# A change to a kernel

A Trainium2 kernel in Tile for eight cores. Each change is traced through the code before it is run; then its result is given, and at the end why.

## The inputs

From the reference program:

~~~python
D_MODEL = 1024
BATCH = 1
SEQ = 1024
DEPTH = 2
DEC_BATCH = 1
DEC_SEQ = 512
PAST_LEN = 128
GRID_W = 64
Q_BLOCK = 128
EPS = 1e-6
ROPE_THETA = 10000.0
NEG_INF = -1e30
A_HEADS = 8
A_HEAD_DIM = 64
DILATED_CONFIGS = ((128, 1), (512, 4), (2048, 16))
MLA_HEADS = 8
MLA_Q_RANK = 256
MLA_KV_RANK = 128
MLA_NOPE_DIM = 64
MLA_ROPE_DIM = 32
MLA_V_DIM = 64
C_HEADS = 16
C_KV_HEADS = 4
C_HEAD_DIM = 64
A_WIDTH = A_HEADS * A_HEAD_DIM
B_WIDTH = MLA_HEADS * MLA_V_DIM
AB_WIDTH = A_WIDTH + B_WIDTH
SPLIT_AB = list(np.cumsum([A_WIDTH, A_WIDTH, A_WIDTH, MLA_Q_RANK, MLA_KV_RANK, MLA_ROPE_DIM]))
IN_AB = 3 * A_WIDTH + MLA_Q_RANK + MLA_KV_RANK + MLA_ROPE_DIM + AB_WIDTH
C_WIDTH = C_HEADS * C_HEAD_DIM
C_KV_WIDTH = C_KV_HEADS * C_HEAD_DIM
SPLIT_C = list(np.cumsum([C_WIDTH, C_KV_WIDTH, C_KV_WIDTH]))
IN_C = C_WIDTH + 2 * C_KV_WIDTH + C_WIDTH
N_EVEN_LAYERS = (DEPTH + 1) // 2
N_ODD_LAYERS = DEPTH // 2
kernel_name = "hybrid_dilated_mla_axial_gqa_encoder"
def setup_float32(seed: int = 0) -> dict:
    key = jax.random.key(0)
    ks = jax.random.split(key, 16)
    def w(k, shape, fan_in):
        return jax.random.normal(k, shape, jnp.float32) * (fan_in ** -0.5)
    def gain(k, shape):
        return 1.0 + 0.05 * jax.random.normal(k, shape, jnp.float32)
    return {
        "x_prompt": jax.random.normal(ks[0], (BATCH, SEQ, D_MODEL), jnp.float32),
        "x_sample": jax.random.normal(ks[1], (DEC_BATCH, DEC_SEQ, D_MODEL), jnp.float32),
        "norm_pre": gain(ks[2], (DEPTH, D_MODEL)),
        "norm_post": gain(ks[3], (DEPTH, D_MODEL)),
        "w_in_ab": w(ks[4], (N_EVEN_LAYERS, D_MODEL, IN_AB), D_MODEL),
        "mla_q_norm": gain(ks[5], (N_EVEN_LAYERS, MLA_Q_RANK)),
        "w_uq": w(ks[6], (N_EVEN_LAYERS, MLA_Q_RANK, MLA_HEADS * (MLA_NOPE_DIM + MLA_ROPE_DIM)), MLA_Q_RANK),
        "mla_kv_norm": gain(ks[7], (N_EVEN_LAYERS, MLA_KV_RANK)),
        "w_ukv": w(ks[8], (N_EVEN_LAYERS, MLA_KV_RANK, MLA_HEADS * (MLA_NOPE_DIM + MLA_V_DIM)), MLA_KV_RANK),
        "w_out_ab": w(ks[9], (N_EVEN_LAYERS, AB_WIDTH, D_MODEL), AB_WIDTH),
        "w_in_c": w(ks[10], (N_ODD_LAYERS, D_MODEL, IN_C), D_MODEL),
        "c_q_norm": gain(ks[11], (N_ODD_LAYERS, C_HEAD_DIM)),
        "c_k_norm": gain(ks[12], (N_ODD_LAYERS, C_HEAD_DIM)),
        "w_out_c": w(ks[13], (N_ODD_LAYERS, C_WIDTH, D_MODEL), C_WIDTH),
    }
def setup_float32(seed=0):
    import zlib
    import numpy as np
    out = dict(_drawn_inputs(seed))
    spreads = {}
    factors = {'mla_q_norm': 3.33}
    for name, (base, spread) in spreads.items():
        noise = np.random.default_rng([zlib.crc32(name.encode()), seed]).standard_normal(out[name].shape)
        drawn = base * np.exp(spread * noise) if base else spread * noise
        out[name] = __import__('jax').numpy.asarray(drawn.astype(out[name].dtype))
    for name, factor in factors.items():
        out[name] = (out[name] * factor).astype(out[name].dtype)
    return out
def setup_inputs():
    return {k: jnp.asarray(v).astype(jnp.bfloat16) for k, v in setup_float32(0).items()}
~~~

## The kernel

This version passes the check below. Parts that the changes do not touch are left out, as marked.

~~~python
import contextlib
import numpy as np
import concourse.bass as bass
import concourse.tile as tile
from concourse import mybir
F32, BF16, F16, I32 = mybir.dt.float32, mybir.dt.bfloat16, mybir.dt.float16, mybir.dt.int32
AF = mybir.ActivationFunctionType
ALU = mybir.AluOpType
AX = mybir.AxisListType
GROUPS = [list(range(8))]
EPS = 1e-6
SHARD = ("core_a", "core_b", "hbm")
TOK = ((0, 128), (128, 64))
WARM = 10
def input_shard_spec():
    return {
        "x_prompt": (None, SHARD, None),
        "x_sample": (None, SHARD, None),
    }
def _tables():
    fr = 10000.0 ** (-np.arange(16) / 16.0)
    rope = np.zeros((8, 128, 576), np.float32)
# ... lines 23 to 40 left out
        cs, sn = np.cos(ang), np.sin(ang)
# ... lines 42 to 44 left out
        ks = (64 * (p // 16) + p % 16)[:, None] + 16 * np.arange(4)[None]
        ds = ks[:, :, None] - (64 * c + np.arange(64))[None, None]
        d = np.abs(np.concatenate([dp.reshape(128, 1024), ds.reshape(128, 256)], 1))
        mult = (d <= 64).astype(int) + ((d % 4 == 0) & (d <= 256)) + (d % 16 == 0)
# ... lines 49 to 52 left out
class Net:
    def __init__(self, tc, ins, outs, safe):
        self.tc, self.nc, self.ins, self.outs, self.safe = tc, tc.nc, ins, outs, safe
        self.n = 0
        self.par = 0
    def nm(self, s):
        self.n += 1
        return f"{'f' if self.safe else 'k'}{s}_{self.n}"
    def sb(self, shape, dt, tag, bufs=1):
        return self.pool.tile(shape, dt, name=self.nm(tag), tag=tag, bufs=bufs)
    def pb(self, shape=(128, 512), dt=F32):
        return self.psum.tile(list(shape), dt, name=self.nm("b"), tag="b", bufs=4)
    def ps(self):
        return self.psum.tile([128, 1024], F32, name=self.nm("s"), tag="s", bufs=2)
    def acopy(self, out, in_, scale=None):
        if scale is None:
            self.nc.scalar.copy(out, in_)
        else:
            self.nc.scalar.activation(out, in_, AF.Copy, scale=scale)
    def vcopy(self, out, in_, scale=None):
        if scale is None:
            self.nc.vector.tensor_copy(out, in_)
        else:
            self.nc.vector.tensor_scalar(out, in_, scale, None, op0=ALU.mult)
    def filler(self, n):
        z = self.ps()
        for i in range(2 * n):
            self.mm(z[:, 0:256], self.zlhs, self.zrhs)
    def mm(self, out, lhsT, rhs, start=True, stop=True):
        self.nc.tensor.matmul(out, lhsT=lhsT, rhs=rhs, start=start, stop=stop)
    def rstd(self, ms, n, eps=EPS):
        nc = self.nc
        rows = ms.shape[0]
        t = self.sb([rows, n], F32, f"rs_t{n}", 2)
        r = self.sb([rows, n], F32, f"rs_r{n}", 4)
        nc.vector.tensor_scalar(t[:], ms, eps, None, op0=ALU.add)
        nc.gpsimd.tensor_tensor(out=r[:], in0=t[:], in1=self.neghalf[:rows, :n], op=ALU.pow)
        return r
    def regroup(self, out, in_):
        self.nc.gpsimd.tensor_copy(
            out.rearrange("p j (r i) -> p j r i", r=8), in_.rearrange("p r (j i) -> p j r i", j=4)
        )
    @contextlib.contextmanager
    def exchange(self, outs, stream=None):
        with self.tc.collective(
            replica_groups=GROUPS, shared_outs=outs, sems=len(outs), stream=self.nm(stream) if stream else None
        ) as cc:
            i = iter(range(len(outs)))
            def send(out, in_, pattern="R p f -> S p R f"):
                k = next(i)
                inc = cc.remote_dma_broadcast_einops(out, in_, remote_sem=cc.sems[k], repeat=pattern)
                sent = cc.last_trigger
                cc.wait_inc(cc.sems[k], inc, acquire=[out])
                return sent
            yield send
    def after(self, dma, trigger):
        self.tc.add_manual_dep(
            dma.ins, trigger.ins.name,
            mybir.DependencyInfo(mybir.DependencyClass.Sync, mybir.DependencyReason.DATA), reason="send first",
        )
    def expo(self, S, groups, nk, nq, scale=1.0, bias=None):
        nc = self.nc
        P = self.sb([128, 1024], BF16, "P", 3 if self.safe else 4)
        if not self.safe:
            if bias is None:
                nc.scalar.activation(P[:], S[:], AF.Exp, scale=scale)
            else:
                h, o, w, zc = bias
                nc.scalar.activation(P[:], S[:], AF.Exp, scale=scale, accum_out=self.zraw[:, zc : zc + 1])
                pv = P[:].rearrange("p (g k) -> p g k", g=groups)
                nc.vector.tensor_tensor(out=pv, in0=pv, in1=self.E[:, h : h + groups, o : o + w], op=ALU.mult)
            return P
        sb = self.sb([128, 1024], F32, "safe_s", 1)
        nc.vector.tensor_scalar(sb[:], S[:], scale, None, op0=ALU.mult)
        if bias is not None:
            h, o, w, zc = bias
            for g in range(groups):
                b = self.sb([128, 1024], F32, "safe_b", 1)
                nc.vector.scalar_tensor_tensor(
                    b[:, :w], in0=self.dist[:, 0, o : o + w], scalar=float(2.0 ** -(h + g + 1)),
                    in1=self.dist[:, 2, o : o + w], op0=ALU.mult, op1=ALU.add,
                )
                v = sb[:, g * w : (g + 1) * w]
                nc.vector.tensor_tensor(out=v, in0=v, in1=b[:, :w], op=ALU.add)
        for g in range(groups):
            v = sb[:, g * nk * nq : (g + 1) * nk * nq].rearrange("p (k q) -> p k q", k=nk)
# ... lines 139 to 146 left out
            mb = self.pb()
            nc.tensor.matmul(mb[:, :nq], lhsT=self.ones32[:nq, :], rhs=dg[:], start=True, stop=True)
            mbs = self.sb([128, nq], F32, "safe_mb", 1)
            nc.vector.tensor_copy(mbs[:], mb[:, :nq])
# ... lines 151 to 153 left out
        nc.scalar.activation(P[:], sb[:], AF.Exp)
        return P
    def normalize(self, o, z, out, zsave=None, gate=None):
        nc = self.nc
        rows, h = z.shape[0], z.shape[1]
        rz = self.sb([rows, h], F32, "rz", 4)
        nc.vector.reciprocal(rz[:], z)
        if gate is not None:
            nc.vector.tensor_scalar(rz[:], rz[:], gate[0], None, op0=ALU.mult)
        nc.vector.tensor_tensor(
            out=out, in0=o, in1=rz[:].unsqueeze(2).to_broadcast([rows, h, 64]), op=ALU.mult
        )
        if gate is not None:
            nc.vector.tensor_tensor(out=out, in0=out, in1=gate[1], op=ALU.mult)
        if zsave is not None:
            nc.vector.tensor_copy(zsave, z)
    def attend(self, units, hooks={}):
        wait = []
        for u, (score, ex, weighted) in enumerate(units):
            S = self.ps()
            score(S)
            P = self.expo(S, **ex)
            if u in hooks:
                hooks[u]()
            wait.append((weighted, P))
            if len(wait) > 2:
                f, p = wait.pop(0)
                f(p)
        for f, p in wait:
            f(p)
    def prompt_units(self, heads, kT, q, v, dst, scale, zs, bias=False, gate=None):
        st = {}
        def unit(i, h):
            def score(S):
                for R in range(8):
                    self.mm(S[:, R * 128 : R * 128 + 128], kT(h, R), q(h))
            def weighted(P):
                if i == 0:
                    st["o"] = self.pb((128, len(heads), 65))
                o = st["o"]
                for R in range(8):
                    self.mm(o[:, i, :], P[:, R * 128 : R * 128 + 128], v(h, R), R == 0, R == 7)
                if i == len(heads) - 1:
                    self.normalize(o[:, :, 0:64], o[:, :, 64], dst, zs, gate)
            ex = dict(groups=1, nk=8, nq=128, scale=scale, bias=(h, 0, 1024, h) if bias else None)
            return score, ex, weighted
        return [unit(i, h) for i, h in enumerate(heads)]
    def sample_unit(self, heads, kT, q, v, dst, scale, zs, bias=None, gate=None):
        def score(S):
            for i, h in enumerate(heads):
                for j in range(4):
                    self.mm(S[:, (i * 4 + j) * 64 : (i * 4 + j) * 64 + 64], kT(h, j), q(h))
        def weighted(P):
            o = self.pb((128, 4, 65))
            for i, h in enumerate(heads):
                for j in range(4):
                    self.mm(o[:64, i, :], P[:, (i * 4 + j) * 64 : (i * 4 + j) * 64 + 64], v(h, j), j == 0, j == 3)
            self.normalize(o[:64, :, 0:64], o[:64, :, 64], dst, zs, gate)
        ex = dict(groups=4, nk=4, nq=64, scale=scale, bias=bias and (heads[0], 1024, 256, bias))
        return score, ex, weighted
    def out_mm(self, yT, w, t, halves=(0, 1), wide=True, ks=range(8), ys=None):
        o, n = TOK[t]
        if ys is None:
            s = self.ps() if wide else None
            ys = [s[:, half * 512 : half * 512 + 512] if wide else self.pb()[:] for half in halves]
        for y, half in zip(ys, halves):
            for k in ks:
                self.mm(y[:n, :], yT[:, k, o : o + n], w[:, k, half * 512 : half * 512 + 512], k == 0, k == 7)
        return ys
    def out_norm(self, ys, gpost, xs, t, msx=None, mid=None):
        nc = self.nc
        n = TOK[t][1]
        ss = self.sb([n, 2], F32, f"oss{t}")
        tts = []
        for half in range(2):
            jk = self.sb([128, 512], BF16, "jk")
            nc.scalar.activation(
                jk[:n, :], ys[half][:n, :], AF.Square, scale=1024.0 ** -0.5, accum_out=ss[:, half : half + 1]
            )
            tt = self.sb([128, 512], BF16, "th", 2)
            nc.vector.tensor_tensor(
                out=tt[:n, :], in0=ys[half][:n, :], in1=gpost[:n, half * 512 : half * 512 + 512], op=ALU.mult
            )
            tts.append(tt)
        ms = self.sb([n, 1], F32, f"oms{t}")
        nc.vector.scalar_tensor_tensor(ms[:], in0=ss[:, 0:1], scalar=EPS, in1=ss[:, 1:2], op0=ALU.add, op1=ALU.add)
        r = self.sb([n, 1], F32, f"orr{t}")
        nc.gpsimd.tensor_tensor(out=r[:], in0=ms[:], in1=self.neghalf[:n, 0:1], op=ALU.pow)
        if mid is not None:
            mid()
        for half in range(2):
            cs = slice(half * 512, half * 512 + 512)
            nc.vector.scalar_tensor_tensor(
                xs[t][:, cs], in0=tts[half][:n, :], scalar=r[:, 0:1], in1=xs[t][:, cs], op0=ALU.mult, op1=ALU.add
            )
            if msx is not None:
                jk = self.sb([128, 512], BF16, "jk")
                nc.scalar.activation(
                    jk[:n, :], xs[t][:, cs], AF.Square, scale=1024.0 ** -0.5, accum_out=msx[:, half : half + 1]
                )
    def run(self, tabs, flag_out=None):
        engines = {
            mybir.EngineType.PE, mybir.EngineType.Activation, mybir.EngineType.DVE, mybir.EngineType.Pool,
            mybir.EngineType.SP,
        }
        with self.tc.manual_schedule(engines=engines):
            self.body(tabs, flag_out)
    def body(self, tabs, flag_out):
        nc, tc, ins = self.nc, self.tc, self.ins
        rope_d, dist_d = tabs
        sb, mm = self.sb, self.mm
        wab, wc = ins["w_in_ab"][0], ins["w_in_c"][0]
        xs = [sb([128, 1024], BF16, "xp"), sb([64, 1024], BF16, "xs")]
        nc.sync.dma_start(out=xs[0][:], in_=ins["x_prompt"][0])
        nc.sync.dma_start(out=xs[1][:], in_=ins["x_sample"][0])
        def wslab(w, ap, c0, c1, after=None):
            d = nc.sync.dma_start(out=w, in_=ap.rearrange("(k p) c -> p k c", p=128)[:, :, c0:c1])
            if after is not None:
                self.after(d, after)
        def gload(eng, dst, src):
            eng.dma_start(out=dst, in_=src.rearrange("(k p) -> p k", p=128), allow_slow_non_contiguous=True)
        gcol = sb([128, 4, 8], BF16, "gcol")
        warm = sb([128, 1], F32, "warm")
# ... lines 277 to 285 left out
        pid = nc.sync.partition_id()
        rope = sb([128, 576], F32, "rope")
        nc.sync.dma_start(out=rope[:], in_=rope_d[bass.ds(pid, 1)].rearrange("c p f -> p (c f)"))
        self.dist = sb([128, 3, 1280], F16, "dist") if self.safe else sb([128, 2, 1280], F16, "gMk")
        nd = 3 if self.safe else 2
# ... lines 291 to 345 left out
        for t, (o, n) in enumerate(TOK):
            ss = sb([n, 1], F32, f"hss{t}")
            h = sb([n, 1024], BF16, f"xn{t}")
            nc.scalar.activation(h[:], xs[t][:], AF.Square, scale=1024.0 ** -0.5, accum_out=ss[:])
            rr.append(self.rstd(ss[:], 1))
            xn.append(h)
        nc.gpsimd.memset(wgk[:, :, 64:128], 0.0)
        nc.scalar.copy(gc32[:, 2, 0:3], gcol[:, 2, 0:3])
        self.acopy(wgk[:, :, 0:64], wukv[:, :, 0:64], gc32[:, 2, 2:3])
        self.acopy(wg[:], wukv[:, :, 64:128], gc32[:, 2, 2:3])
        tps = []
        for t, (o, n) in enumerate(TOK):
# ... lines 358 to 364 left out
        def bias_exp(*hs):
            for h in hs:
                if not self.safe:
                    nc.scalar.activation(self.E[:, h, :], self.dist[:, 0, :], AF.Exp, scale=float(2.0 ** -(h + 1)))
        def bias_mult(*hs):
            for h in hs:
                if not self.safe:
                    nc.vector.tensor_tensor(out=self.E[:, h, :], in0=self.E[:, h, :], in1=self.dist[:, 1, :], op=ALU.mult)
# ... lines 373 to 383 left out
        cqT = sb([128, 2, 192], BF16, "cqT")
        def ka_pair(m, cp):
            kp = self.pb((128, 2, 192))
            for i in range(2):
                for k in range(8):
                    mm(kp[:, i, :], w_ka[:, k, (m + i) * 128 : (m + i + 1) * 128], hT[:, k, :], k == 0, k == 7)
            cp(sendK[:, m * 192 : (m + 2) * 192], kp[:].rearrange("p a b -> p (a b)"))
# ... lines 391 to 394 left out
            jk = sb([128, 512], BF16, "jk")
# ... lines 396 to 417 left out
        def uq_columns(k):
            for d0, s0, n in ((0, 0, 96), (96, 80, 16), (112, 64, 16)):
                self.vcopy(wuqx[:, k, :, d0 : d0 + n], wuqh[:, k, :, s0 : s0 + n], gc32[:, 2, k : k + 1])
# ... lines 421 to 435 left out
        with self.exchange([gR[64:128], gMvf, gMkf, gK[:], gVs[:]]) as send:
# ... lines 437 to 451 left out
            for m in range(0, 8, 2):
# ... lines 453 to 456 left out
                nc.vector.tensor_tensor(
                    out=qmT[:, m : m + 2, :], in0=qp[:], in1=rope[:, 384:576].unsqueeze(1).to_broadcast([128, 2, 192]),
                    op=ALU.mult,
                )
            ka_pair(2, self.acopy)
            bias_exp(3, 4)
            for t, (o, n) in enumerate(TOK):
                vp = self.pb()
                for k in range(8):
                    mm(vp[:n, :], hT[:, k, o : o + n], w_va[:, k, :], k == 0, k == 7)
                dst = sendKv if t == 0 else sendVs[:, 8:16]
                self.acopy(dst[:, :, 0:64], vp[:n, :].rearrange("p (h c) -> p h c", h=8))
            send(gK[:], sendK[:])
            send(
                gVs[:], sendVs[:].rearrange("p h c -> p (h c)").rearrange_multi_partition("(j p) f -> j p f", j=4),
                "R j p f -> S (R p) j f",
            )
        bias_exp(5, 6, 7)
        for R in range(8):
# ... lines 476 to 479 left out
        wslab(w_gate[:], wab, 1952, 2976, sentK)
        w_o0 = sb([128, 8, 1024], BF16, "w16")
        wslab(w_o0[:], ins["w_out_ab"][0], 0, 1024)
        w_kv1 = sb([128, 8, 512], BF16, "w8")
        wslab(w_kv1[:], wc, 1024, 1536)
        gpost = []
        for l in range(2):
            gpost.append(sb([128, 1024], BF16, f"gpost{l}"))
            nc.sync.dma_start(out=gpost[l][:], in_=ins["norm_post"][l].partition_broadcast(128))
        gload(nc.sync, gcol[:, 1, :], ins["norm_pre"][1])
        gqk = sb([128, 2, 64], BF16, "gqk")
# ... lines 491 to 498 left out
        O = [sb([128, 1024], BF16, "xn0"), sb([64, 1024], BF16, "xn1")]
        yT = sb([128, 8, 192], BF16, "sendM")
        gT = sb([128, 8, 192], BF16, "gT")
        mla_scale = 96.0 ** -0.5
        def Oh(t, c0):
            return O[t][:, c0 : c0 + 256].rearrange("p (h c) -> p h c", h=4)
        def qa_pair(m):
            qp = self.pb((128, 2, 192))
            for i in range(2):
                for k in range(8):
                    mm(qp[:, i, :], w_qa[:, k, (m + i) * 128 : (m + i + 1) * 128], hT[:, k, :], k == 0, k == 7)
            v = qTp[:].rearrange("p (m two) q -> p m two q", two=2)
            self.vcopy(v[0:64, m : m + 2, 0, :], qp[0:64], scale=0.125)
            self.vcopy(v[64:128, m : m + 2, 1, :], qp[64:128], scale=0.125)
        def gate_pair(c):
            g = self.pb((128, 2, 192))
            for i in range(2):
                for k in range(8):
                    mm(g[:, i, :], w_gate[:, k, (c + i) * 128 : (c + i + 1) * 128], hT[:, k, :], k == 0, k == 7)
            th = sb([128, 2, 192], F32, "th", 2)[:]
            nc.scalar.activation(th, g[:], AF.Tanh, scale=0.5)
            nc.vector.scalar_tensor_tensor(gT[:, c : c + 2, :], in0=th, scalar=1.0, in1=g[:], op0=ALU.add, op1=ALU.mult)
        heads = [list(range(4 * hg, 4 * hg + 4)) for hg in range(2)]
        units = []
        for hg in range(2):
            units += self.prompt_units(
                heads[hg], lambda h, R: gMk[:, R, h, 0:128], lambda h: qmT[:, h, 0:128],
                lambda h, R: gMv[:, R, h, :], Oh(0, 512 + hg * 256), mla_scale, zall[:, 0, 4 * hg : 4 * hg + 4],
            )
        for hg in range(2):
            units.append(self.sample_unit(
                heads[hg], lambda h, j: gMs[:, h, j, :], lambda h: qmT[:, h, 128:192],
                lambda h, j: gVs[:, j, h * 65 : h * 65 + 65], Oh(1, 512 + hg * 256), mla_scale,
                zall[:64, 1, 4 * hg : 4 * hg + 4],
            ))
        late = []
        for hg in range(2):
            late.append(self.sample_unit(
                heads[hg], lambda h, j: gKk[:, h // 2, j, :], lambda h: qTp[:, h, 128:192],
                lambda h, j: gVs[:, j, 520 + h * 65 : 585 + h * 65], Oh(1, hg * 256), 1.0,
                zall[:64, 1, 8 + 4 * hg : 12 + 4 * hg], bias=8 + hg,
            ))
        for hg in range(2):
            units += self.prompt_units(
                heads[hg], lambda h, R: gK[:, R, (h // 2) * 192 : (h // 2) * 192 + 128], lambda h: qTp[:, h, 0:128],
                lambda h, R: gK[:, R, 768 + h * 65 : 833 + h * 65], Oh(0, hg * 256), 1.0,
                zall[:, 0, 8 + 4 * hg : 12 + 4 * hg], bias=True,
            )
            if hg == 0:
                units += late
        def gated(t, kk):
            o, n = TOK[t]
            tp = self.pb((128, 4, 128), BF16)
            for k in range(4):
                nc.tensor.transpose(tp[:, k, :n], O[t][:, (kk + k) * 128 : (kk + k + 1) * 128], ident[:n, :n])
            nc.vector.scalar_tensor_tensor(
                yT[:, kk : kk + 4, o : o + n], in0=tp[:, :, :n], scalar=0.5, in1=gT[:, kk : kk + 4, o : o + n],
                op0=ALU.mult, op1=ALU.mult,
            )
        hooks = {
            4: lambda: qa_pair(0), 6: lambda: qa_pair(2), 17: lambda: gate_pair(4),
            18: lambda: (gate_pair(6), gated(0, 4), gated(1, 4)), 19: lambda: gate_pair(0),
        }
        self.attend(units, hooks)
        gate_pair(2)
        w_qg = sb([128, 2, 8, 1024], BF16, "gM")
        w_q1, w_gate1 = w_qg[:, 0], w_qg[:, 1]
        wslab(w_q1, wc, 0, 1024)
        wslab(w_gate1, wc, 1536, 2560)
        w_o1 = sb([128, 8, 1024], BF16, "w16" if self.safe else "wE")
        wslab(w_o1[:], ins["w_out_c"][0], 0, 1024)
        x1 = xs
        hT1 = sb([128, 8, 192], BF16, "hT")
        rx, rh = {}, {}
        def transposed(t):
            o, n = TOK[t]
            for kk in range(0, 8, 4):
                tp = self.pb((128, 4, 128), BF16)
                for k in range(4):
                    nc.tensor.transpose(tp[:, k, :n], x1[t][:, (kk + k) * 128 : (kk + k + 1) * 128], ident[:n, :n])
                nc.vector.tensor_tensor(
                    out=hT1[:, kk : kk + 4, o : o + n], in0=tp[:, :, :n],
                    in1=gcol[:, 1, kk : kk + 4].unsqueeze(2).to_broadcast([128, 4, n]), op=ALU.mult,
                )
        def row_scale(t, msx):
            n = TOK[t][1]
            m = sb([n, 1], F32, f"mx{t}")
            nc.vector.scalar_tensor_tensor(m[:], in0=msx[:, 0:1], scalar=EPS, in1=msx[:, 1:2], op0=ALU.add, op1=ALU.add)
            r = sb([n, 1], F32, f"rx{t}")
            nc.gpsimd.tensor_tensor(out=r[:], in0=m[:], in1=self.neghalf[:n, 0:1], op=ALU.pow)
            h = sb([n, 1], F32, f"rh{t}")
            nc.vector.tensor_scalar(h[:], r[:], 0.5, None, op0=ALU.mult)
            rx[t], rh[t] = r, h
        def qk_rope(x, n, H, t, w, out):
            W = H * 64
            self.par = 1 - self.par
            xv = sb([128, 512], F16, ("wuq", "gR")[self.par])
            nc.scalar.activation(xv[:n, :W], x, AF.Copy, scale=rx[t][:, 0:1])
            sq = sb([128, 512], F16, "wgk")
            ms = sb([128, 8], F32, "qms", 2)
            nc.scalar.activation(sq[:n, :W], xv[:n, :W], AF.Square, scale=0.125)
            t1 = sb([128, 512], F16, ("wg", "qt1")[self.par])
            t2 = sb([128, 512], F16, "sendMv")
            nc.vector.tensor_tensor(
                out=t1[:n, :W].rearrange("p (h d) -> p h d", h=H), in0=xv[:n, :W].rearrange("p (h d) -> p h d", h=H),
                in1=AB[:n, t, w, 0, :].unsqueeze(1).to_broadcast([n, H, 64]), op=ALU.mult,
            )
            nc.vector.tensor_reduce(ms[:n, :H], sq[:n, :W].rearrange("p (h d) -> p h d", h=H), axis=AX.X, op=ALU.add)
            r = self.rstd(ms[:n, :H], H)
            xr = xv[:n, :W].rearrange("p (h a b j) -> p h a b j", h=H, a=2, b=2)
            tv = t2[:n, :W].rearrange("p (h a b j) -> p h a b j", h=H, a=2, b=2)
            bv = AB[:n, t, w, 1, :].rearrange("p (a b j) -> p a b j", a=2, b=2)
            for b in range(2):
                nc.vector.tensor_tensor(
                    out=tv[:, :, :, b, :], in0=xr[:, :, :, 1 - b, :],
                    in1=bv[:, :, b, :].unsqueeze(1).to_broadcast([n, H, 2, 16]), op=ALU.mult,
                )
            nc.vector.tensor_tensor(out=t1[:n, :W], in0=t1[:n, :W], in1=t2[:n, :W], op=ALU.add)
            def scaled():
                if H == 4:
                    ov, iv = out.rearrange("p (h d) -> p h d", h=H), t1[:n, :W].rearrange("p (h d) -> p h d", h=H)
                    rv = r[:n, :H].unsqueeze(2).to_broadcast([n, H, 64])
                else:
                    ov = out.rearrange("p (i two d) -> p two i d", two=2, i=4)
                    iv = t1[:n, :].rearrange("p (two i d) -> p two i d", two=2, i=4)
                    rv = r[:n, :].rearrange("p (two i) -> p two i", two=2).unsqueeze(3).to_broadcast([n, 2, 4, 64])
                nc.vector.tensor_tensor(out=ov, in0=iv, in1=rv, op=ALU.mult)
            return scaled
        AB = sb([128, 2, 2, 2, 64], F16, "wukv")
        for t in range(2):
            for w in range(2):
                g = gqk[:, w, :]
                ro = rope[:, 192 * t : 192 * t + 192]
                nc.gpsimd.tensor_tensor(out=AB[:, t, w, 0, :], in0=ro[:, 64:128], in1=g, op=ALU.mult)
                gs = g.rearrange("p (a b j) -> p a b j", a=2, b=2)
                sv = ro[:, 128:192].rearrange("p (a b j) -> p a b j", a=2, b=2)
                dv = AB[:, t, w, 1, :].rearrange("p (a b j) -> p a b j", a=2, b=2)
                for b in range(2):
                    nc.gpsimd.tensor_tensor(out=dv[:, :, b, :], in0=sv[:, :, b, :], in1=gs[:, :, 1 - b, :], op=ALU.mult)
        send1 = sb([128, 648], BF16, "sendK")
        send1s = sb([64, 4, 65], BF16, "sendVs")
        nc.gpsimd.memset(send1[:, 256:520], 1.0)
        nc.gpsimd.memset(send1s[:], 1.0)
        kvs = {}
        def kv_mm(t):
            o, n = TOK[t]
            kp = self.pb()
            for k in range(8):
                mm(kp[:n, :], hT1[:, k, o : o + n], w_kv1[:, k, :], k == 0, k == 7)
            kvs[t] = kp
        def kv_post(t):
            o, n = TOK[t]
            kp = kvs[t]
            dst = send1[:, 256:516].rearrange("p (h c) -> p h c", h=4) if t == 0 else send1s[:]
            kk = sb([n, 256], BF16, f"latn{t}")
            fin = qk_rope(kp[:n, 0:256], n, 4, t, 1, kk[:])
            self.acopy(dst[:, :, 0:64], kp[:n, 256:512].rearrange("p (h c) -> p h c", h=4), rx[t][:, 0:1])
            return kk, fin
        def k_send(t, kk):
            o, n = TOK[t]
            tp = self.pb((128, 2, 128), BF16)
            for m in range(2):
                nc.tensor.transpose(tp[:, m, :n], kk[:, m * 128 : m * 128 + 128], ident[:n, :n])
            c = (0, 520)[t]
            nc.vector.tensor_copy(send1[:, c : c + 2 * n].rearrange("p (m q) -> p m q", m=2), tp[:, :, :n])
        g1all = sb([128, 5184], BF16, "gK")
        g1 = g1all[:, 0:4160].rearrange("p (r c) -> p r c", r=8)
        g1sk = g1all[:, 4160:5184].rearrange("p (r c) -> p r c", r=8)
        g1s = sb([128, 4, 260], BF16, "gVs")
        qT1 = sb([128, 2, 2, 4, 192], BF16, "gMk")
        nc.gpsimd.memset(qT1[:], 0.0)
        qq = [sb([128, 1024], BF16, "xn0"), sb([64, 1024], BF16, "xn1")]
        sg = [sb([128, 1024], BF16, "qmT"), sb([64, 1024], BF16, "qTp")]
        qps = {}
        def q_mm(half, t):
            o, n = TOK[t]
            qp = self.pb()
            for k in range(8):
                mm(qp[:n, :], hT1[:, k, o : o + n], w_q1[:, k, half * 512 : half * 512 + 512], k == 0, k == 7)
            qps[half, t] = qp
        def q_post(half, t):
            n = TOK[t][1]
            return qk_rope(qps[half, t][:n, :], n, 8, t, 0, qq[t][:, half * 512 : half * 512 + 512])
        def q_turn(half, t):
            o, n = TOK[t]
            tp = self.pb((128, 4, 128), BF16)
            qv = qq[t][:].rearrange("p (m i e) -> p m i e", m=2, i=4)
            for i in range(4):
                nc.tensor.transpose(tp[:, i, :n], qv[:, half, i, :], ident[:n, :n])
            self.acopy(qT1[0:64, half, 0, :, o : o + n], tp[0:64, :, :n])
            self.vcopy(qT1[64:128, half, 1, :, o : o + n], tp[64:128, :, :n])
        def gate1(t, half):
            o, n = TOK[t]
            cs = slice(half * 512, half * 512 + 512)
            g = self.pb()
            for k in range(8):
                mm(g[:n, :], hT1[:, k, o : o + n], w_gate1[:, k, cs], k == 0, k == 7)
            th = sb([128, 512], F32, "wuqx")
            nc.scalar.activation(th[:n, :], g[:n, :], AF.Tanh, scale=rh[t][:, 0:1])
            nc.vector.scalar_tensor_tensor(sg[t][:, cs], in0=th[:n, :], scalar=1.0, in1=g[:n, :], op0=ALU.add, op1=ALU.mult)
        msx = [sb([n, 2], F32, f"msx{t}") for t, (o, n) in enumerate(TOK)]
        ys = {}
        gated(0, 0)
        ys[0] = self.out_mm(yT, w_o0, 0)
        gated(1, 0)
        def layer0_ok():
            a = sb([128, 32], F32, "oka")
            b = sb([128, 10], F32, "okb")
            mn = sb([128, 2], F32, "okm")
            zf = zall[:].rearrange("p a b -> p (a b)")
            nc.vector.tensor_scalar(a[:], zf, 1e-6, None, op0=ALU.is_ge)
            nc.vector.scalar_tensor_tensor(a[:], in0=zf, scalar=1e30, in1=a[:], op0=ALU.is_le, op1=ALU.mult)
            nc.vector.tensor_scalar(b[:], self.zraw[:], 1e24, None, op0=ALU.is_le)
            nc.vector.tensor_reduce(mn[:, 0:1], a[:], axis=AX.X, op=ALU.min)
            nc.vector.tensor_reduce(mn[:, 1:2], b[:], axis=AX.X, op=ALU.min)
            nc.vector.tensor_tensor(out=send1[:, 516:517], in0=mn[:, 0:1], in1=mn[:, 1:2], op=ALU.mult)
        layer0_ok()
        self.out_norm(ys[0], gpost[0], xs, 0, msx[0])
        ys[1] = self.out_mm(yT, w_o0, 1)
        transposed(0)
        row_scale(0, msx[0])
        kv_mm(0)
        self.out_norm(ys[1], gpost[0], xs, 1, msx[1])
        k0, fin0 = kv_post(0)
        q_mm(0, 0)
        transposed(1)
        row_scale(1, msx[1])
        fin0()
        with self.exchange([g1, g1sk, g1s[:]]) as send:
            k_send(0, k0)
            send(g1, send1[:, 0:520])
            q_mm(1, 0)
            f00 = q_post(0, 0)
            kv_mm(1)
            f10 = q_post(1, 0)
            f00()
            q_turn(0, 0)
            k1, fin1 = kv_post(1)
            f10()
            gate1(0, 0)
            q_turn(1, 0)
            fin1()
            k_send(1, k1)
            send(g1sk, send1[:, 520:648])
            send(
                g1s[:], send1s[:].rearrange("p h c -> p (h c)").rearrange_multi_partition("(j p) f -> j p f", j=4),
                "R j p f -> S (R p) j f",
            )
        gate1(0, 1)
        q_mm(0, 1)
        g1k = sb([128, 2, 4, 128], BF16, "gT")
        q1s = {}
        def q_sample(half):
            q1s[half] = q_post(half, 1)
        def g1k_regroup():
            for a in range(2):
                self.regroup(g1k[:, a], g1sk[:, :, a * 64 : a * 64 + 64])
        O1 = [sb([128, 1024], BF16, "xn0"), sb([64, 1024], BF16, "xn1")]
        yT1 = sb([128, 8, 192], BF16, "sendM")
        gout = sb([128, 2, 8, 1024], BF16, "gM")
        gop, gos = gout[:, 0], gout[0:64, 1]
        def Og(x, t, g):
            return x[t][:, g * 256 : g * 256 + 256].rearrange("p (h c) -> p h c", h=4)
        def p_units(g):
            return self.prompt_units(
                list(range(4)), lambda i, R: g1[:, R, (g // 2) * 128 : (g // 2) * 128 + 128],
                lambda i: qT1[:, g // 2, g % 2, i, 0:128], lambda i, R: g1[:, R, 256 + g * 65 : 321 + g * 65],
                Og(O1, 0, g), 0.125, None, gate=(rh[0][:, 0:1], Og(sg, 0, g)),
            )
        def s_unit(g):
            return self.sample_unit(
                list(range(4)), lambda i, j: g1k[:, g // 2, j, :], lambda i: qT1[:, g // 2, g % 2, i, 128:192],
                lambda i, j: g1s[:, j, g * 65 : g * 65 + 65],
                Og(O1, 1, g), 0.125, None, gate=(rh[1][:, 0:1], Og(sg, 1, g)),
            )
        def turn(t, kk, n_k, cp):
            o, n = TOK[t]
            tp = self.pb((128, 4, 128), BF16)
            for k in range(n_k):
                nc.tensor.transpose(tp[:, k, :n], O1[t][:, (kk + k) * 128 : (kk + k + 1) * 128], ident[:n, :n])
            cp(yT1[:, kk : kk + n_k, o : o + n], tp[:, :n_k, :n])
        x2 = x1
        def sample_out():
            self.out_norm(ys[1], gpost[1], x2, 1)
            with self.exchange([gos], "e") as send:
                send(gos, x2[1][:])
            nc.sync.dma_start(out=self.outs[1][0].rearrange("(r p) d -> p r d", r=8), in_=gos)
        def sample_mm(half):
            ys[1] = (ys[1] if half else []) + self.out_mm(yT1, w_o1, 1, (half,), False)
        def prompt_mm(ks, first=False):
            ys[0] = self.out_mm(yT1, w_o1, 0, (0, 1), False, ks, None if first else ys[0])
        units = p_units(0) + p_units(1) + [s_unit(g) for g in range(4)] + p_units(2) + p_units(3)
        hooks = {
            0: lambda: q_sample(0), 1: lambda: q_mm(1, 1), 2: lambda: (q1s[0](), q_sample(1)), 3: lambda: q_turn(0, 1),
            4: lambda: (q1s[1](), g1k_regroup()), 5: lambda: q_turn(1, 1),
            6: lambda: gate1(1, 0), 9: lambda: gate1(1, 1),
            13: lambda: turn(1, 0, 4, self.vcopy), 14: lambda: turn(1, 4, 4, self.vcopy),
            15: lambda: sample_mm(0), 16: lambda: sample_mm(1), 17: lambda: sample_out(),
            18: lambda: turn(0, 0, 4, self.vcopy), 19: lambda: prompt_mm(range(4), True),
        }
        self.attend(units, hooks)
        turn(0, 4, 2, self.vcopy)
        prompt_mm(range(4, 6))
        turn(0, 6, 2, self.vcopy)
        if flag_out is not None:
            okc = sb([128, 1], BF16, "okc")
            nc.vector.tensor_reduce(okc[:], g1[:, :, 516], axis=AX.X, op=ALU.min)
            mx = sb([1, 2], F32, "mx")
            for w in range(2):
                nc.vector.tensor_reduce(mx[:, w : w + 1], gqk[0:1, w, :], axis=AX.X, op=ALU.max, apply_absolute_value=True)
            pr = sb([1, 1], F32, "pr")
            nc.vector.tensor_tensor(out=pr[:], in0=mx[:, 0:1], in1=mx[:, 1:2], op=ALU.mult)
            ok1 = sb([1, 1], F32, "ok1")
            nc.vector.tensor_scalar(ok1[:], pr[:], 8.0, 60.0, op0=ALU.mult, op1=ALU.is_le)
        prompt_mm(range(6, 8))
        self.out_norm(ys[0], gpost[1], x2, 0)
        with self.exchange([gop], "f") as send:
            send(gop, x2[0][:])
        nc.sync.dma_start(out=self.outs[0][0].rearrange("(r p) d -> p r d", r=8), in_=gop)
        if flag_out is not None:
            cnt = self.pb()
            mm(cnt[0:1, 0:1], okc[:], self.ones[:])
            ok2 = sb([1, 1], F32, "ok2")
            nc.vector.scalar_tensor_tensor(ok2[:], in0=cnt[0:1, 0:1], scalar=127.5, in1=ok1[:], op0=ALU.is_ge, op1=ALU.mult)
            nc.vector.tensor_scalar(flag_out, ok2[:], 0.5, None, op0=ALU.is_lt)
def kernel(tc, ins, outs):
    nc = tc.nc
    rope, dist = _tables()
    tabs = (nc.inline_tensor(rope, name="rope_tab"), nc.inline_tensor(dist, name="dist_tab"))
    with tc.sbuf_pool(name="flagp", bufs=1) as fp:
        flag = fp.tile([1, 1], I32, name="flag")
        net = Net(tc, ins, outs, False)
        with tc.sbuf_pool(name="sb", bufs=1) as net.pool, tc.psum_pool(name="ps", bufs=1) as net.psum:
            net.run(tabs, flag[:])
        rv = nc.values_load(flag[0:1, 0:1], min_val=0, max_val=1)
        with tc.If(rv != 0):
            net = Net(tc, ins, outs, True)
            with tc.sbuf_pool(name="sb2", bufs=1) as net.pool, tc.psum_pool(name="ps2", bufs=1) as net.psum:
                net.run(tabs)
~~~

## The check

Each version is built for the chip and then run in the instruction-level simulator with its race detector on. The run must end, and the outputs must be finite and agree with the reference within bounds. A version can fail by a data race, a semaphore race, a deadlock, NaN or inf, wrong values, a read of memory that it has not written, or a refusal by the build. The simulator fills memory that was never written with NaN and refuses most reads of bytes that still belong to an earlier tile. Tile gives a tile its slot at its first write; tiles of one tag take their slots in the order in which the code first writes them, while other ready work may be reordered; a deadlock over slots is found when the kernel is built. The race detector takes semaphore waits and drains, with what follows from them, as order. Queue order serves between TensorE's matmuls and transposes, except in the row-tile case below; on another engine it does not order a compute instruction's write after an earlier compute instruction's read, whatever the distance. It also counts as data races, when nothing orders them, two engines on one PSUM bank and 32-partition quadrant, reads included; two matmuls from different row tiles of one tiling mode into one bank and quadrant; and two Pool instructions in which different Q7 cores both read or both write the same 16 partitions, the cores being counted from each operand's start partition. A wait on an engine's compute instruction covers its earlier compute instructions. Most reads of SBUF or PSUM bytes last written under another tensor's name are refused, padding included.

## Change 1, to the kernel above

~~~diff
--- before.py
+++ after.py
@@ -220,7 +220,7 @@
             for k in ks:
                 self.mm(y[:n, :], yT[:, k, o : o + n], w[:, k, half * 512 : half * 512 + 512], k == 0, k == 7)
         return ys
-    def out_norm(self, ys, gpost, xs, t, msx=None, mid=None):
+    def out_norm(self, ys, gpost, xs, t, msx=None):
         nc = self.nc
         n = TOK[t][1]
         ss = self.sb([n, 2], F32, f"oss{t}")
@@ -239,18 +239,18 @@
         nc.vector.scalar_tensor_tensor(ms[:], in0=ss[:, 0:1], scalar=EPS, in1=ss[:, 1:2], op0=ALU.add, op1=ALU.add)
         r = self.sb([n, 1], F32, f"orr{t}")
         nc.gpsimd.tensor_tensor(out=r[:], in0=ms[:], in1=self.neghalf[:n, 0:1], op=ALU.pow)
-        if mid is not None:
-            mid()
-        for half in range(2):
-            cs = slice(half * 512, half * 512 + 512)
-            nc.vector.scalar_tensor_tensor(
-                xs[t][:, cs], in0=tts[half][:n, :], scalar=r[:, 0:1], in1=xs[t][:, cs], op0=ALU.mult, op1=ALU.add
-            )
-            if msx is not None:
-                jk = self.sb([128, 512], BF16, "jk")
-                nc.scalar.activation(
-                    jk[:n, :], xs[t][:, cs], AF.Square, scale=1024.0 ** -0.5, accum_out=msx[:, half : half + 1]
+        def add():
+            for half in range(2):
+                cs = slice(half * 512, half * 512 + 512)
+                nc.vector.scalar_tensor_tensor(
+                    xs[t][:, cs], in0=tts[half][:n, :], scalar=r[:, 0:1], in1=xs[t][:, cs], op0=ALU.mult, op1=ALU.add
                 )
+                if msx is not None:
+                    jk = self.sb([128, 512], BF16, "jk")
+                    nc.scalar.activation(
+                        jk[:n, :], xs[t][:, cs], AF.Square, scale=1024.0 ** -0.5, accum_out=msx[:, half : half + 1]
+                    )
+        return add
     def run(self, tabs, flag_out=None):
         engines = {
             mybir.EngineType.PE, mybir.EngineType.Activation, mybir.EngineType.DVE, mybir.EngineType.Pool,
@@ -557,10 +557,9 @@
             )
         hooks = {
             4: lambda: qa_pair(0), 6: lambda: qa_pair(2), 17: lambda: gate_pair(4),
-            18: lambda: (gate_pair(6), gated(0, 4), gated(1, 4)), 19: lambda: gate_pair(0),
+            18: lambda: (gate_pair(6), gated(0, 4), gated(1, 4)), 19: lambda: (gate_pair(0), gate_pair(2), gated(1, 0)),
         }
         self.attend(units, hooks)
-        gate_pair(2)
         w_qg = sb([128, 2, 8, 1024], BF16, "gM")
         w_q1, w_gate1 = w_qg[:, 0], w_qg[:, 1]
         wslab(w_q1, wc, 0, 1024)
@@ -654,13 +653,13 @@
             fin = qk_rope(kp[:n, 0:256], n, 4, t, 1, kk[:])
             self.acopy(dst[:, :, 0:64], kp[:n, 256:512].rearrange("p (h c) -> p h c", h=4), rx[t][:, 0:1])
             return kk, fin
-        def k_send(t, kk):
+        def k_send(t, kk, cp):
             o, n = TOK[t]
             tp = self.pb((128, 2, 128), BF16)
             for m in range(2):
                 nc.tensor.transpose(tp[:, m, :n], kk[:, m * 128 : m * 128 + 128], ident[:n, :n])
             c = (0, 520)[t]
-            nc.vector.tensor_copy(send1[:, c : c + 2 * n].rearrange("p (m q) -> p m q", m=2), tp[:, :, :n])
+            return lambda: cp(send1[:, c : c + 2 * n].rearrange("p (m q) -> p m q", m=2), tp[:, :, :n])
         g1all = sb([128, 5184], BF16, "gK")
         g1 = g1all[:, 0:4160].rearrange("p (r c) -> p r c", r=8)
         g1sk = g1all[:, 4160:5184].rearrange("p (r c) -> p r c", r=8)
@@ -698,9 +697,19 @@
             nc.vector.scalar_tensor_tensor(sg[t][:, cs], in0=th[:n, :], scalar=1.0, in1=g[:n, :], op0=ALU.add, op1=ALU.mult)
         msx = [sb([n, 2], F32, f"msx{t}") for t, (o, n) in enumerate(TOK)]
         ys = {}
+        ys[0] = self.out_mm(yT, w_o0, 0, (0, 1), False, range(4, 8))
         gated(0, 0)
-        ys[0] = self.out_mm(yT, w_o0, 0)
-        gated(1, 0)
+        self.out_mm(yT, w_o0, 0, (0, 1), False, range(4), ys[0])
+        add0 = self.out_norm(ys[0], gpost[0], xs, 0, msx[0])
+        ys[1] = self.out_mm(yT, w_o0, 1)
+        add0()
+        transposed(0)
+        row_scale(0, msx[0])
+        add1 = self.out_norm(ys[1], gpost[0], xs, 1, msx[1])
+        kv_mm(0)
+        k0, fin0 = kv_post(0)
+        q_mm(0, 0)
+        fin0()
         def layer0_ok():
             a = sb([128, 32], F32, "oka")
             b = sb([128, 10], F32, "okb")
@@ -713,47 +722,35 @@
             nc.vector.tensor_reduce(mn[:, 1:2], b[:], axis=AX.X, op=ALU.min)
             nc.vector.tensor_tensor(out=send1[:, 516:517], in0=mn[:, 0:1], in1=mn[:, 1:2], op=ALU.mult)
         layer0_ok()
-        self.out_norm(ys[0], gpost[0], xs, 0, msx[0])
-        ys[1] = self.out_mm(yT, w_o0, 1)
-        transposed(0)
-        row_scale(0, msx[0])
-        kv_mm(0)
-        self.out_norm(ys[1], gpost[0], xs, 1, msx[1])
-        k0, fin0 = kv_post(0)
-        q_mm(0, 0)
+        kc = k_send(0, k0, self.acopy)
+        f00 = q_post(0, 0)
+        kc()
+        with self.exchange([g1]) as send:
+            send(g1, send1[:, 0:520])
+        gate1(0, 0)
+        f00()
+        add1()
+        q_turn(0, 0)
         transposed(1)
         row_scale(1, msx[1])
-        fin0()
-        with self.exchange([g1, g1sk, g1s[:]]) as send:
-            k_send(0, k0)
-            send(g1, send1[:, 0:520])
-            q_mm(1, 0)
-            f00 = q_post(0, 0)
-            kv_mm(1)
-            f10 = q_post(1, 0)
-            f00()
-            q_turn(0, 0)
-            k1, fin1 = kv_post(1)
-            f10()
-            gate1(0, 0)
-            q_turn(1, 0)
-            fin1()
-            k_send(1, k1)
-            send(g1sk, send1[:, 520:648])
-            send(
-                g1s[:], send1s[:].rearrange("p h c -> p (h c)").rearrange_multi_partition("(j p) f -> j p f", j=4),
-                "R j p f -> S (R p) j f",
-            )
-        gate1(0, 1)
-        q_mm(0, 1)
+        kv_mm(1)
+        k1, fin1 = kv_post(1)
         g1k = sb([128, 2, 4, 128], BF16, "gT")
-        q1s = {}
-        def q_sample(half):
-            q1s[half] = q_post(half, 1)
+        fq = {}
+        def sample_k():
+            k_send(1, k1, self.vcopy)()
+            with self.exchange([g1sk, g1s[:]], "s") as send:
+                send(g1sk, send1[:, 520:648])
+                send(
+                    g1s[:], send1s[:].rearrange("p h c -> p (h c)").rearrange_multi_partition("(j p) f -> j p f", j=4),
+                    "R j p f -> S (R p) j f",
+                )
+        def q_norm(half, t):
+            fq[half, t] = q_post(half, t)
         def g1k_regroup():
             for a in range(2):
                 self.regroup(g1k[:, a], g1sk[:, :, a * 64 : a * 64 + 64])
-        O1 = [sb([128, 1024], BF16, "xn0"), sb([64, 1024], BF16, "xn1")]
+        O1 = [sb([128, 1024], BF16, "rope"), sb([64, 1024], BF16, "xn1")]
         yT1 = sb([128, 8, 192], BF16, "sendM")
         gout = sb([128, 2, 8, 1024], BF16, "gM")
         gop, gos = gout[:, 0], gout[0:64, 1]
@@ -778,8 +775,10 @@
                 nc.tensor.transpose(tp[:, k, :n], O1[t][:, (kk + k) * 128 : (kk + k + 1) * 128], ident[:n, :n])
             cp(yT1[:, kk : kk + n_k, o : o + n], tp[:, :n_k, :n])
         x2 = x1
+        def sample_norm():
+            fq["s"] = self.out_norm(ys[1], gpost[1], x2, 1)
         def sample_out():
-            self.out_norm(ys[1], gpost[1], x2, 1)
+            fq["s"]()
             with self.exchange([gos], "e") as send:
                 send(gos, x2[1][:])
             nc.sync.dma_start(out=self.outs[1][0].rearrange("(r p) d -> p r d", r=8), in_=gos)
@@ -789,12 +788,14 @@
             ys[0] = self.out_mm(yT1, w_o1, 0, (0, 1), False, ks, None if first else ys[0])
         units = p_units(0) + p_units(1) + [s_unit(g) for g in range(4)] + p_units(2) + p_units(3)
         hooks = {
-            0: lambda: q_sample(0), 1: lambda: q_mm(1, 1), 2: lambda: (q1s[0](), q_sample(1)), 3: lambda: q_turn(0, 1),
-            4: lambda: (q1s[1](), g1k_regroup()), 5: lambda: q_turn(1, 1),
-            6: lambda: gate1(1, 0), 9: lambda: gate1(1, 1),
+            0: lambda: (q_mm(0, 1), fin1()), 1: lambda: (sample_k(), q_norm(0, 1)), 2: lambda: q_mm(1, 1),
+            3: lambda: (fq[0, 1](), q_turn(0, 1), q_norm(1, 1)), 4: lambda: (q_mm(1, 0), g1k_regroup()),
+            5: lambda: (fq[1, 1](), q_turn(1, 1)), 6: lambda: (q_norm(1, 0), gate1(1, 0)),
+            7: lambda: fq[1, 0](), 8: lambda: q_turn(1, 0), 9: lambda: gate1(1, 1), 10: lambda: gate1(0, 1),
+            12: lambda: turn(0, 0, 4, self.vcopy),
             13: lambda: turn(1, 0, 4, self.vcopy), 14: lambda: turn(1, 4, 4, self.vcopy),
-            15: lambda: sample_mm(0), 16: lambda: sample_mm(1), 17: lambda: sample_out(),
-            18: lambda: turn(0, 0, 4, self.vcopy), 19: lambda: prompt_mm(range(4), True),
+            15: lambda: sample_mm(0), 16: lambda: sample_mm(1), 17: lambda: sample_norm(), 18: lambda: sample_out(),
+            19: lambda: prompt_mm(range(4), True),
         }
         self.attend(units, hooks)
         turn(0, 4, 2, self.vcopy)
@@ -811,7 +812,7 @@
             ok1 = sb([1, 1], F32, "ok1")
             nc.vector.tensor_scalar(ok1[:], pr[:], 8.0, 60.0, op0=ALU.mult, op1=ALU.is_le)
         prompt_mm(range(6, 8))
-        self.out_norm(ys[0], gpost[1], x2, 0)
+        self.out_norm(ys[0], gpost[1], x2, 0)()
         with self.exchange([gop], "f") as send:
             send(gop, x2[0][:])
         nc.sync.dma_start(out=self.outs[0][0].rearrange("(r p) d -> p r d", r=8), in_=gop)
~~~

### Trace

1. Hunks in order.
- `out_norm` loses `mid`. The residual add becomes a returned closure `add`, so `th`, `orr{t}` live longer.
- Layer 0 hook 19 gains `gate_pair(2)` and `gated(1, 0)`: PSUM tag `b`, `gT`, `yT`.
- `k_send` returns its copy as a lambda, with engine `cp`.
- Layer 0 tail: `out_mm` for prompt rows split into `range(4, 8)`, then `range(4)`, in two `b` tiles. `add0`, `add1`, `layer0_ok` move.
- The three-output exchange splits into `[g1]` and `[g1sk, g1s]` (stream "s").
- `O1[0]` moves from tag `xn0` to `rope`.
- Layer 1 hooks are reshuffled. `sample_norm` splits from `sample_out`. The last `out_norm` gets `()`.

2. Is every `add` called? `add0()`, `add1()`, `fq["s"]()` and the trailing `()` cover all four calls. `xs[0]` is updated by `add0()` before `transposed(0)`, and `xs[1]` by `add1()` before `transposed(1)`. `msx[0]` is filled inside `add0` before `row_scale(0, ...)`. The two `th` slots taken by `out_norm(1)` are held until `add1()`; between them `gate1` takes its `th` from tag `wuqx`, so nothing waits on a held slot.

3. Hook 19 of layer 0. The units are 4+4+2+4+2+4 = 20, and the late sample units are 14 and 15. `attend` pops unit u-2 after the hooks of u, so 14 and 15 are finished at u=16 and u=17. `gated(1, 0)` at u=19 reads `O[1][:, 0:512]`, complete by then, and `gT[:, 0:4]`, written by the two gate pairs just before it. The `b` tiles at that point are the open `o` (first written at u=18), two `g` and one `tp`: four of four, and the `g` tiles are freed by Activation and DVE work already queued.

4. The split `out_mm`. The call is `ys[0] = self.out_mm(yT, w_o0, 0, (0, 1), False, range(4, 8))`. The body is `self.mm(y[:n, :], ..., k == 0, k == 7)`, with `start` taken from `k == 0`.
- First call, half 0: k=4 start False, stop False; k=5 and k=6 the same; k=7 start False, stop True. Half 1 is identical in its own tile.
- Then `gated(0, 0)`, a transpose into another `b` tile, writes `yT[:, 0:4, 0:128]`.
- Second call, `range(4)` with `ys[0]`: k=0 start **True**, stop False; k=1, 2, 3 start False.

Does k=0 preserve the sum of k=4..7? By the Trainium skill's page on PSUM, a `first_mm` matmul clears the written-bits of its whole bank over the written quadrants and overwrites its output. Here y is `[128, 512]` F32, the full bank over all four quadrants. So the partial sum of k=4..7 is replaced by the k=0 product, and k=1..3 add to that. The final y is the sum over k=0..3 only. The MLA half of `yT` (chunks 4 to 7) never reaches the prompt rows.

5. The other side of the same fault: k=4 has no start on a fresh tile. The slot belonged earlier to a gate tile or to `o`. In a gate tile the i=1 group's start cleared the bank, so columns 192 to 383 keep set bits; in `o` the last group leaves 195 to 259. Elsewhere the bits are clear and the matmul overwrites. On set columns k=4 adds to old data, which is then thrown away by k=0. Does that count as a refused read of another tile's bytes? The skill says TensorE has no PSUM read port and the add happens at the memory, so no instruction operand names those bytes as a read. The check's wording leaves open whether an accumulate counts. After k=0 the bank holds finite values in any case.

6. Is the loss visible? `out_norm` takes Square sums and the gpost product from this y, and its result goes into `xs[0]`. Losing four of eight chunks changes the normalised row at the scale of the row itself. Layer 1 reads `xs[0]` through `transposed(0)` and also through the final residual. `row_scale` does not repair it. The safe path runs the same `body`, so the flag cannot restore it either.

7. Could a build deadlock over slots come first? Tag `b`, four slots: the tail holds two y plus one tp; then kp; then q(0,0) with k_send's tp, whose copy `kc()` stands after `q_post(0, 0)` on Activation and depends on nothing later. In layer 1, at u=4 `o` and q(1,0) are held, and u=5 adds a tp. At u=16 there are `o` and two y. After u=19 there are `o` and two y, with the tp of `turn(0, 4, 2)` as the fourth. Tag `s`: `ys[1]` wide is read by `out_norm(1)` before `kv_mm(0)`. No cycle.

8. `qk_rope` parity: kv0, q00, kv1, q01, q11, q10 alternate. `t1` of kv1 is read by `fin1()` at hook 0, before q11 takes the same slot at hook 3. `fq[0, 1]()` at hook 3 precedes q10 at hook 6. These close.

9. `O1[0]` under `rope`: 2048 bytes within the 2304 of the F32 tile. The printed last reader of rope is the Pool build of `AB`, long before unit 3's normalize. `qq[0]` keeps `xn0` for `q_turn(1, 0)` at hook 8. That rename closes an overlap that the old tag would have had.

10. Hook data: `sample_k` (1) precedes `g1k_regroup` (4) and s_unit 8. `turn(0, 0, 4)` at hook 12 reads groups 0 and 1, finished at u=9. `gate1(0, 1)` at 10 precedes the normalize of p_units(2). `q_turn(1, 0)` at 8 precedes unit 12. Layer 1's `prompt_mm` starts with `range(4)`, so its k=0 is first, unlike the layer 0 split.

11. Weighing. The certain fault, on every schedule, is that k=0's start discards k=4..7 of the prompt output projection; it gives finite but wrong outputs. Possible and earlier is a refusal at k=4 if an accumulate onto an old tile's bytes is taken as a read. No deadlock or race was found ahead of it. The forecast is wrong values.

Verdict before the run: it gives wrong values (chance of passing: 3 in 100).

### Result

The version read memory that it had not written, or went out of bounds.

~~~text
concourse.bass_interp.WorkerFailure: Worker process crashed during simulation: 1 (exit code 1), 2 (exit code 1), 3 (exit code 1), 4 (exit code 1), 5 (exit code 1), 6 (exit code 1), 7 (exit code 1), 8 (exit code 1)
Worker 1 raised RuntimeError: Attempt to read data for psum tensor kb_177_1144 (id: 59) accessed memory that's potentially conflicting with
- kb_156_1037 (line 64, id: 56)
~~~

## Trying a fix

Step 5 found it, beside step 4. Counting names, kb_177 is the first y tile of `range(4, 8)`; kb_156 is the g tile of `gate_pair(0)`, and line 64 belongs to it. A repair must start the group at its first issued chunk and nowhere later.

~~~diff
--- before.py
+++ after.py
@@ -212,6 +212,7 @@
         ex = dict(groups=4, nk=4, nq=64, scale=scale, bias=bias and (heads[0], 1024, 256, bias))
         return score, ex, weighted
-    def out_mm(self, yT, w, t, halves=(0, 1), wide=True, ks=range(8), ys=None):
+    def out_mm(self, yT, w, t, halves=(0, 1), wide=True, ks=range(8), ys=None, last=7):
         o, n = TOK[t]
+        fresh = ys is None
         if ys is None:
             s = self.ps() if wide else None
@@ -219,5 +220,8 @@
         for y, half in zip(ys, halves):
             for k in ks:
-                self.mm(y[:n, :], yT[:, k, o : o + n], w[:, k, half * 512 : half * 512 + 512], k == 0, k == 7)
+                self.mm(
+                    y[:n, :], yT[:, k, o : o + n], w[:, k, half * 512 : half * 512 + 512],
+                    fresh and k == ks[0], k == last,
+                )
         return ys
     def out_norm(self, ys, gpost, xs, t, msx=None):
@@ -698,7 +702,7 @@
         msx = [sb([n, 2], F32, f"msx{t}") for t, (o, n) in enumerate(TOK)]
         ys = {}
-        ys[0] = self.out_mm(yT, w_o0, 0, (0, 1), False, range(4, 8))
+        ys[0] = self.out_mm(yT, w_o0, 0, (0, 1), False, range(4, 8), last=3)
         gated(0, 0)
-        self.out_mm(yT, w_o0, 0, (0, 1), False, range(4), ys[0])
+        self.out_mm(yT, w_o0, 0, (0, 1), False, range(4), ys[0], last=3)
         add0 = self.out_norm(ys[0], gpost[0], xs, 0, msx[0])
         ys[1] = self.out_mm(yT, w_o0, 1)
~~~

In each half, k=4 now starts the bank and overwrites, k=5 to 7 and 0 to 3 add, and only k=3 stops. All other calls keep their flags: fresh ones begin at chunk 0, and the later `prompt_mm` calls pass tiles and never start. No tile or slot is added. The remaining risk is a second fault in the reordered tail or the split exchange, which the crash hid; steps 7 to 10 hold on recount, so a pass is likely. Chance of passing: 84 in 100.

The patched version passed the check.

The pass confirms that the split projection runs cleanly and agrees with the reference once the group starts at its first issued chunk; the patched version was not run on a chip. It cures the fault and gives up nothing of the change: the split order, the closures and the two exchanges stay. The moved `stop` was not tested apart from the moved `start`, so the run does not show that it was needed.

## Why change 1 failed

By the Trainium skill's page on PSUM, a matmul without `first_mm` adds wherever a written-bit is set, and a matmul with `first_mm` clears the bits of its bank over the quadrants that it writes. So here the first matmul issued into the reused slot must carry it. Before the change each `out_mm` accumulation began at k=0, so `k == 0` named that matmul. After it, k=4 is issued first into the slot that `kb_156` had used, with `start` False.

A chip would be harmed: the stale sum itself would be discarded, but k=0 with start drops chunks 4 to 7 of the prompt projection (not run).

The trace in hindsight. Step 5 met the deciding place and left it: "no instruction operand names those bytes as a read". It leaned on the engine's lack of a PSUM read port, though it had just said that on set columns the matmul "adds to old data". An add over set bits uses the old contents, and the simulator refused it as a read of an earlier tile's bytes.

The step also left the slot's owner open among gate tiles and `o`; counting names back settles it.

Step 11 then ranked step 4's certain loss above this, although k=4 runs before k=0 and a refusal there stops the run. Step 4's fault is real by the code and the skill page, but no run shows it alone; the patched version lacks it, as k=0 no longer starts.

To carry over. When a change reorders or splits the K loop of an accumulation, check, where the group has its bank to itself, that the first matmul issued in it carries `start` and no later one does. Where groups share a bank and quadrant, a `start` of one also clears the written-bits of another that is still open. A first matmul without `start` adds to the slot's previous tile wherever written-bits remain set, and the simulator refuses that as a read.
